# A change to a kernel

A Trainium2 kernel in raw Bass. Each change is traced through the code before it is run; then its result is given, and at the end why.

## The inputs

From the reference program:

~~~python
D_MODEL = 1024
BATCH = 1
SEQ = 512
DEPTH = 2
D_MIX = 1024
M_HEADS = 4
M_HEAD_DIM = 96
M_WIDTH = M_HEADS * M_HEAD_DIM
M_CHUNK = 128
CONV_WIDTH = 4
A_HEADS = 6
A_NOPE = 64
A_ROPE = 32
A_QK_DIM = A_NOPE + A_ROPE
A_V_DIM = 64
A_WIDTH = A_HEADS * A_V_DIM
A_Q_RANK = 256
A_KV_RANK = 128
ROPE_THETA = 10000.0
Q_BLOCK = 128
C_GROUPS = 4
C_GROUP_DIM = 64
C_WIDTH = C_GROUPS * C_GROUP_DIM
C_CHUNK = 128
IN_SIZES = (M_WIDTH, M_WIDTH, M_WIDTH, M_WIDTH, M_HEADS, M_HEADS,
            A_Q_RANK, A_KV_RANK, A_ROPE, C_WIDTH, C_WIDTH)
D_IN = 4 * M_WIDTH + 2 * M_HEADS + A_Q_RANK + A_KV_RANK + A_ROPE + 2 * C_WIDTH
N_GROUPS = 4
EXPERTS_PER_GROUP = 8
N_EXPERTS = N_GROUPS * EXPERTS_PER_GROUP
TOP_K = 2
D_EXPERT = 256
MOE_BLOCK = 256
EPS = 1e-6
N_MEM = 256
HEAD_DIM = 64
ROT_DIM = HEAD_DIM // 4
ROPE_THETA_2 = 500000.0
NEG_INF = -1e30
N_MIXERS = 3
A_HEADS_2 = D_MODEL // HEAD_DIM
A_WIDTH_2 = A_HEADS_2 * HEAD_DIM
A_PATTERNS = ((128, 1), (512, 4), (2048, 16))
def setup_inputs(seed=0):
    out = dict(first_inputs(seed))
    for name, value in second_inputs(seed + 1).items():
        if name != "x":
            out[name + "_2"] = value
    return out
def setup_inputs(seed=0):
    import zlib
    import numpy as np
    out = dict(_drawn_inputs(seed))
    spreads = {}
    factors = {'m_conv_b': 3.65,
     'a_q_norm': 4.406,
     'a_kv_norm': 2.764,
     'a_q_head_norm': 5.742,
     'a_k_head_norm': 4.276,
     'c_v_norm': 8.0,
     'c_b_s': 2.912,
     'ffn_norm': 3.095,
     'b_group': 8.0,
     'b_expert': 5.574,
     'b_lam_q1_2': 64.0,
     'b_lam_k1_2': 64.0,
     'b_lam_q2_2': 200.0,
     'b_lam_k2_2': 8.0,
     'mem_pre_g_2': 3.049,
     'ffn_post_g_2': 3.163,
     'b_sub_g_2': 19.262}
    for name, (base, spread) in spreads.items():
        noise = np.random.default_rng([zlib.crc32(name.encode()), seed]).standard_normal(out[name].shape)
        drawn = base * np.exp(spread * noise) if base else spread * noise
        out[name] = jnp.asarray(drawn.astype(out[name].dtype))
    for name, factor in factors.items():
        out[name] = (out[name] * factor).astype(out[name].dtype)
    return out
~~~

## The kernel

This version passes the check below. Parts that the changes do not touch are left out, as marked.

~~~python
import concourse.bass as bass
from concourse import mybir
from contextlib import ExitStack
P = 128
D = 1024
S = 512
TT = S // P
KC = D // P
LAYERS = 2
BANK = 512
EPS = 1e-6
M_HEADS, M_DIM = 4, 96
# ... lines 13 to 60 left out
def program(nc, a):
# ... lines 62 to 66 left out
    with ctx:
# ... lines 68 to 85 left out
        ps = ctx.enter_context(nc.psum_tensor("ps", [P, 8, BANK], f32))
# ... lines 87 to 151 left out
        def take(engine, what, n=1):
# ... lines 153 to 1600 left out
        UNITS = KC * TT
        def dilated_pe(pe):
# ... lines 1603 to 1633 left out
            def output(n):
                c, t = divmod(n, TT)
                pe.wait_ge(l_probT_act, n + 1)
                pe.wait_ge(l_probT_dve, n + 1)
                if t == 0 and c:
                    pe.wait_ge(l_out_read, c)
                for s in range(TT):
                    for j in range(2):
                        at = 2 * D + c * P + j * HD
                        m = T.matmul(ps[j * HD:(j + 1) * HD, 6, t * P:(t + 1) * P], qkv[:, s, at:at + HD],
                                     l_probT[n % 4][:, j, s, :], start=s == 0, stop=s == TT - 1)
                m.then_inc(l_out, 1)
            turn_q(0)
            turn_k(0)
            for i in range(UNITS + 3):
                if i < UNITS:
                    scores(i)
                if 0 <= i - 2 < UNITS:
# ... lines 1652 to 1656 left out
                if 0 <= i - 3 < UNITS:
                    output(i - 3)
        def dilated_dve(dve):
# ... lines 1660 to 1683 left out
            for i in range(UNITS + 2):
                if i < UNITS:
                    masked(i)
                if 0 <= i - 1 < UNITS:
# ... lines 1688 to 1690 left out
                if 0 <= i - 2 < UNITS:
                    copy_probs(i - 2)
        def dilated_act(act):
# ... lines 1694 to 1709 left out
            def finish(c):
                act.wait_ge(l_out, (c + 1) * TT)
                A.activation(featv[:, c, :], ps[:, 6, :], ACT.Copy).then_inc(l_out_read, 1)
            queries(0)
            for i in range(UNITS + 3):
                if i < UNITS:
# ... lines 1716 to 1718 left out
                if 0 <= i - 2 < UNITS:
                    copy_probs(i - 2)
                if i >= 6 and i % TT == 2:
                    finish(i // TT - 1)
        def dilated_pool(pool):
            for n in range(UNITS):
                pool.wait_ge(l_inverted, n + 1)
                for j in range(2):
                    op = G.tensor_scalar(l_prob[n % 4][:, j, :], l_prob[n % 4][:, j, :], l_rinv[:, n % 4, j:j + 1], 1.0,
                                         ALU.mult, ALU.mult)
                op.then_inc(l_scaled, 1)
        def dilated(name, eng, l):
            if name == "pe":
                reads_settled(name, eng)
                eng.wait_ge(rotated, l + 1)
                mix_settled(name, eng, l)
                dilated_pe(eng)
            if name == "dve":
                eng.wait_ge(par2_loaded[1], 32)
                dilated_dve(eng)
            if name == "act":
                dilated_act(eng)
            if name == "pool":
                dilated_pool(eng)
        neg_lam = stat[:, 200:201]
        d_qT, d_kT = [view(tmp, i * 1024, S) for i in range(2)], [view(tmp, i * 1024 + 512, S) for i in range(2)]
        d_prob = [view(tmp, 2048 + i * 1024, 2, S) for i in range(4)]
        d_diff = [view(tmp, 6144 + i * 512, S) for i in range(2)]
        d_probT = [view(tmp, 7168 + i * 512, TT, P) for i in range(3)]
        d_junk = [view(tmp, 8704 + i * P, P) for i in range(6)]
        d_nmax, d_rsum, d_rinv = view(stat, 0, 4, 2), view(stat, 8, 4, 2), view(stat, 16, 4, 2)
        d_plain, d_small = view(stat, 32, 2, TT), view(stat, 40, 2, TT)
        d_roots, d_large, d_fits, d_factor = (view(stat, 48 + 16 * i, 2, 2, TT) for i in range(4))
        Q0, U0 = KC, UNITS
        def differential_pe(pe, l):
            def turn_q(c):
                if c:
                    pe.wait_ge(l_kT_ready, Q0 + c)
                if c >= 5:
                    pe.wait_ge(d_outT, c - 4)
                for t in range(TT):
                    m = T.transpose(ps[:, 7, t * P:(t + 1) * P], qkv[:, t, c * P:(c + 1) * P], ident)
                m.then_inc(l_q_turned, 1)
            def turn_k(c):
                pe.wait_ge(l_qT_ready, Q0 + c + 1)
                for t in range(TT):
                    m = T.transpose(ps[:, 7, t * P:(t + 1) * P], qkv[:, t, D + c * P:D + (c + 1) * P], ident)
                m.then_inc(l_k_turned, 1)
            def turn_out(c):
                pe.wait_ge(d_out_scaled, c + 1)
                pe.wait_ge(l_kT_ready, Q0 + min(c + 5, KC))
                if c:
                    pe.wait_ge(d_outT, c)
                for t in range(TT):
                    m = T.transpose(ps[:, 7, t * P:(t + 1) * P], qkv[:, t, c * P:(c + 1) * P], ident)
                m.then_inc(d_out_turned, 1)
            def scores(n):
                c, t = divmod(n, TT)
                if t == 0:
                    pe.wait_ge(l_kT_ready, Q0 + c + 1)
                if n >= 2:
                    pe.wait_ge(l_probs, U0 + n - 1)
                for j in range(2):
                    h = slice(j * HD, (j + 1) * HD)
                    m = T.matmul(ps[:, (n % 2) * 2 + j, :], d_qT[c % 2][h, t * P:(t + 1) * P], d_kT[c % 2][h, :],
                                 start=True, stop=True)
                m.then_inc(l_scores, 1)
            def turn_diff(n):
                pe.wait_ge(d_mixed, n + 1)
                if n:
                    pe.wait_ge(d_probT_ready, n)
                for s in range(TT):
                    m = T.transpose(ps[:, 4, s * P:(s + 1) * P], d_diff[n % 2][:, s * P:(s + 1) * P], ident)
                m.then_inc(d_turned, 1)
            def output(n):
                c, t = divmod(n, TT)
                pe.wait_ge(d_probT_ready, n + 1)
                if n >= 2:
                    pe.wait_ge(d_read, n - 1)
                for s in range(TT):
                    m = T.matmul(ps[:, 5 + n % 2, 0:P], d_probT[n % 3][:, s, :], qkv[:, s, 2 * D + c * P:2 * D + (c + 1) * P],
                                 start=s == 0, stop=s == TT - 1)
# ... lines 1801 to 1811 stand in the diff
                    turn_k(i // TT + 1)
                if i % TT == 0 and i >= 16:
                    turn_out(i // TT - 4)
                if 0 <= i - 3 < UNITS:
                    turn_diff(i - 3)
                if i >= UNITS:
# ... lines 1818 to 1824 stand in the diff
                pe.wait_ge(d_outT, c + 1)
                if c < KC - 1:
                    for t in range(TT):
                        out_products(pe, t, (c,))
        def differential_dve(dve, l):
            def keys(c):
                dve.wait_ge(l_k_turned, Q0 + c + 1)
                if c >= 2:
                    dve.wait_ge(l_scores, U0 + (c - 1) * TT)
                V.tensor_copy(d_kT[c % 2], ps[:, 7, :]).then_inc(l_kT_ready, 1)
            def maximum(n):
                dve.wait_ge(l_scores, U0 + n + 1)
                if n >= 4:
                    dve.wait_ge(l_probs, U0 + n - 3)
                V.tensor_reduce(d_nmax[:, n % 4, :], ps[:, (n % 2) * 2:(n % 2) * 2 + 2, :], AX.X, ALU.max,
                                negate=True).then_inc(d_max, 1)
            def invert(n):
                dve.wait_ge(l_probs, U0 + n + 1)
                if n >= 4:
                    dve.wait_ge(d_weighed, n - 3)
                V.reciprocal(d_rinv[:, n % 4, :], d_rsum[:, n % 4, :]).then_inc(l_inverted, 1)
            def mixed(n):
                dve.wait_ge(d_weighed, n + 1)
                if n >= 2:
                    dve.wait_ge(d_turned, n - 1)
                V.scalar_tensor_tensor(out=d_diff[n % 2], in0=d_prob[n % 4][:, 0, :], scalar=d_rinv[:, n % 4, 0:1],
                                       in1=d_prob[n % 4][:, 1, :], op0=ALU.mult, op1=ALU.add).then_inc(d_mixed, 1)
            def finish(n):
                c, t = divmod(n, TT)
                dve.wait_ge(l_out, U0 + n + 1)
                V.tensor_copy(qkv[:, t, c * P:(c + 1) * P], ps[:, 5 + n % 2, 0:P]).then_inc(d_read, 1)
            def square_sum(n):
                c, t = divmod(n, TT)
                o = qkv[:, t, c * P:(c + 1) * P]
                dve.wait_ge(d_read, n + 1)
                V.tensor_scalar(d_junk[n % 2], o, 1e15, -1e15, ALU.min, ALU.max)
                dve.drain()
                V.tensor_tensor_reduce(out=d_junk[4 + n % 2], in0=d_junk[n % 2], in1=d_junk[n % 2], scale=1.0, scalar=0.0, op0=ALU.mult, op1=ALU.add,
                                       accum_out=d_plain[:, c % 2, t:t + 1])
            def chunk_sums(c):
                k = c % 2
                if c >= 2:
                    dve.wait_ge(d_out_scaled, c - 1)
                dve.drain()
                V.tensor_scalar(d_roots[:, k, 0, :], d_plain[:, k, :], 1.0 / P, None, ALU.mult)
                dve.wait_ge(d_squared, (c + 1) * TT)
                V.tensor_scalar(d_large[:, k, 0, :], d_small[:, k, :], 2.0 ** -60, None, ALU.is_ge)
                V.tensor_scalar(d_fits[:, k, 0, :], d_small[:, k, :], 2.0 ** -4, 2.0 ** -66, ALU.is_lt, ALU.mult)
# ... lines 1873 to 1879 stand in the diff
                    keys(i // TT + 1)
                if 0 <= i - 1 < UNITS:
# ... lines 1882 to 1893 stand in the diff
                if c >= 2:
                    act.wait_ge(l_scores, U0 + (c - 1) * TT)
                A.activation(d_qT[c % 2], ps[:, 7, :], ACT.Copy, scale=float(HD) ** -0.5).then_inc(l_qT_ready, 1)
            def expo(n):
                act.wait_ge(d_max, n + 1)
                if n >= 4:
                    act.wait_ge(d_mixed, n - 3)
                for j in range(2):
                    op = A.activation(d_prob[n % 4][:, j, :], ps[:, (n % 2) * 2 + j, :], ACT.Exp, bias=d_nmax[:, n % 4, j:j + 1],
                                      accum_out=d_rsum[:, n % 4, j:j + 1])
                op.then_inc(l_probs, 1)
            def copy_diff(n):
                act.wait_ge(d_turned, n + 1)
                if n >= 3:
                    act.wait_ge(l_out, U0 + n - 2)
                A.activation(d_probT[n % 3], ps[:, 4, :].rearrange("p (s q) -> p s q", s=TT), ACT.Copy).then_inc(d_probT_ready, 1)
            def square(n):
                c, t = divmod(n, TT)
                act.wait_ge(d_read, n + 1)
                if t == 0 and c >= 2:
                    act.wait_ge(d_sums, c - 1)
                if n >= 2:
                    act.wait_ge(d_squared, n - 1)
                A.activation(d_junk[2 + n % 2], qkv[:, t, c * P:(c + 1) * P], ACT.Square, scale=2.0 ** -66,
                             accum_out=d_small[:, c % 2, t:t + 1]).then_inc(d_squared, 1)
            def copy_out(c):
# ... lines 1920 to 1934 stand in the diff
                copy_out(c)
        def differential_pool(pool):
            def weigh(n):
                pool.wait_ge(l_inverted, U0 + n + 1)
                G.tensor_tensor(out=d_rinv[:, n % 4, 1:2], in0=neg_lam, in1=d_rinv[:, n % 4, 1:2], op=ALU.mult)
                pool.drain()
                G.tensor_scalar(d_prob[n % 4][:, 1, :], d_prob[n % 4][:, 1, :], d_rinv[:, n % 4, 1:2], 1.0,
                                ALU.mult, ALU.mult).then_inc(d_weighed, 1)
            def roots(c):
                k = c % 2
                plain = d_roots[:, k, 0, :]
                pool.wait_ge(d_sums, c + 1)
                G.tensor_scalar(plain, plain, EPS, None, ALU.add)
                pool.drain()
                both = d_roots[:, k].rearrange("p a t -> p (a t)")
                G.tensor_tensor(out=both, in0=both, in1=bcast(stat[:, 255:256], [P, 2 * TT]), op=ALU.pow)
            def choose_root(c):
                k = c % 2
                plain, far, factor = d_roots[:, k, 0, :], d_roots[:, k, 1, :], d_factor[:, k, 0, :]
                pool.drain()
                G.tensor_tensor(out=far, in0=far, in1=d_fits[:, k, 0, :], op=ALU.mult)
                pool.drain()
                G.tensor_tensor(out=far, in0=far, in1=plain, op=ALU.subtract)
                pool.drain()
                G.tensor_tensor(out=far, in0=far, in1=d_large[:, k, 0, :], op=ALU.mult)
                pool.drain()
                G.tensor_tensor(out=factor, in0=plain, in1=far, op=ALU.add)
            def scale_out(c):
                k = c % 2
                pool.drain()
                for t in range(TT):
                    o = qkv[:, t, c * P:(c + 1) * P]
                    m = G.tensor_scalar(o, o, d_factor[:, k, 0, t:t + 1], 1.0 - LAM_INIT, ALU.mult, ALU.mult)
                m.then_inc(d_out_scaled, 1)
            pool.wait_ge(lam_ready, 1)
# ... lines 1970 to 1981 stand in the diff
                scale_out(c)
        def difference_weight(name, eng):
            lam = p2(1, "lam").rearrange("p (a w) -> p a w", a=4)
            pair = stat[:, 201:203]
            if name == "dve":
                V.tensor_tensor(lam[:, 0, :], lam[:, 0, :], lam[:, 1, :], ALU.mult)
                V.tensor_tensor(lam[:, 2, :], lam[:, 2, :], lam[:, 3, :], ALU.mult)
                eng.drain()
                V.tensor_reduce(stat[:, 201:202], lam[:, 0, :], AX.X, ALU.add)
                V.tensor_reduce(stat[:, 202:203], lam[:, 2, :], AX.X, ALU.add).then_inc(lam_sums, 1)
            if name == "act":
                eng.wait_ge(lam_sums, 1)
                A.activation(pair, pair, ACT.Exp).then_inc(lam_exps, 1)
            if name == "dve":
                eng.wait_ge(lam_exps, 1)
                V.tensor_tensor(neg_lam, stat[:, 202:203], stat[:, 201:202], ALU.subtract)
                eng.drain()
                V.tensor_scalar(neg_lam, neg_lam, -LAM_INIT, None, ALU.add).then_inc(lam_ready, 1)
        def differential(name, eng, l):
            if name == "pe":
                reads_settled(name, eng)
                eng.wait_ge(rotated, l + 1)
                mix_settled(name, eng, l)
                differential_pe(eng, l)
            if name == "dve":
                differential_dve(eng, l)
            if name == "act":
                differential_act(eng, l)
            if name == "pool":
                differential_pool(eng)
        LO, HI = slice(0, S // 2), slice(S // 2, S)
        LOW_K, HIGH_K = slice(0, KC // 2), slice(KC // 2, KC)
        quarters = [view(wk, i * 256, 256) for i in range(8)] + [view(rows, i * 256, 256) for i in range(4)]
        feat_diff = [view(big, i * 1024, KC // 2, 256) for i in range(4)]
        w_sum = [[view(big, 4096 * (1 + b) + i * 1024, KC // 2, 256) for i in range(4)] for b in range(2)]
        mix_feat_sum = [view(tmp, i * 1024, KC // 2, 256) for i in range(4)]
        mix_w_diff = [view(tmp, 4096 + i * 1024, KC // 2, 256) for i in range(4)]
        mix_staged = [view(tmp, 8192 + i * 256, 256) for i in range(8)]
        STAGES = ("mix", "query", "gate", "down")
        FAST = {"mix": 10, "query": 2, "gate": FC - 2, "down": 4}
        UP_FULL, SILU = {k: 7 for k in STAGES}, {"mix": 3, "query": 3, "gate": 5, "down": 5}
        HIDDEN, ADDED = {"mix": 4, "query": 4, "gate": 6, "down": 4}, {k: 3 for k in STAGES}
        SUMS = {"mix": 6, "query": 2, "gate": FC // 2, "down": DOWN_SLOTS}
        def stage_base(per, halves, l, stage):
            each = [per[k] * FAST[k] // halves for k in STAGES]
            return l * sum(each) + sum(each[:STAGES.index(stage)])
        def g_full(stage, l, n, i):
            return LAYERS * PAIRS + stage_base(UP_FULL, 2, l, stage) + 7 * (n // 2) + 4 * (n % 2) + i + 1
        def g_act(stage, l, n, i):
            return LAYERS * PAIRS + stage_base(SILU, 1, l, stage) + SILU[stage] * n + i + 1
        def g_dve(stage, l, n, i):
            return LAYERS * PAIRS + stage_base(HIDDEN, 1, l, stage) + HIDDEN[stage] * n + i + 1
        def g_pool(stage, l, n, i):
            return stage_base(ADDED, 1, l, stage) + 3 * n + i + 1
        def g_sums(stage, l, b):
            return l * sum(SUMS.values()) + sum(SUMS[k] for k in STAGES[:STAGES.index(stage)]) + b + 1
        def form_differences(dve, b11, b12, b21, b22, into):
            t1, t2, t3, t4 = into
            V.tensor_tensor(t1, b12, b11, ALU.subtract)
            V.tensor_tensor(t3, b22, b12, ALU.subtract)
            dve.drain()
            V.tensor_tensor(t2, b22, t1, ALU.subtract)
            dve.drain()
            return V.tensor_tensor(t4, b21, t2, ALU.subtract)
        def form_sums(dve, a11, a12, a21, a22, into):
            s1, s2, s3, s4 = into
            V.tensor_tensor(s1, a21, a22, ALU.add)
            V.tensor_tensor(s3, a11, a21, ALU.subtract)
            dve.drain()
            V.tensor_tensor(s2, s1, a11, ALU.subtract)
            dve.drain()
            return V.tensor_tensor(s4, a12, s2, ALU.subtract)
        def differences(dve, w, into):
            lo, hi = w[:, LOW_K, :], w[:, HIGH_K, :]
            form_differences(dve, lo[:, :, LO], lo[:, :, HI], hi[:, :, LO], hi[:, :, HI], into).then_inc(blocks_summed, 1)
        def sums(dve, w, into):
            lo, hi = w[:, LOW_K, :], w[:, HIGH_K, :]
            form_sums(dve, lo[:, :, LO], hi[:, :, LO], lo[:, :, HI], hi[:, :, HI], into).then_inc(blocks_summed, 1)
        def weight_sums(dve, n, w, b):
            dve.wait_ge(w_loaded[n % 2], 16 * (n // 2 + 1))
# ... lines 2062 to 2242 left out
        def out_products(pe, t, ks):
            for k in ks:
                assert k == begun["next"][t]
                m = T.matmul(begun["banks"][t], featv[:, k, t * P:(t + 1) * P], begun["w"][:, k, :], start=k == 0, stop=k == KC - 1)
                begun["next"][t] = k + 1
            return m
        def out_projection(name, eng, l, post, nxt, attended=False):
# ... lines 2250 to 2256 left out
            for half in range(2):
# ... lines 2258 to 2263 left out
                for t in range(TT):
                    if name == "pe" and going:
                        out_products(eng, t, range(begun["next"][t], KC)).then_inc(bank_full, 1)
# ... lines 2267 to 2392 left out
        def memory_attention_pe(pe, l):
# ... lines 2394 to 2409 left out
            def output(h):
                pe.wait_ge(x_probT, u0 + (h + 1) * TT)
                if h >= 2:
                    pe.wait_ge(x_out_read, h0 + h - 1)
                for j in range(2):
                    for s in range(MT):
                        m = T.matmul(ps[:, 4 + 2 * (h % 2) + j, :], m_v[:, s, h * X_DIM + j * P:h * X_DIM + (j + 1) * P],
                                     x_probTs[h % 2][:, s, :], start=s == 0, stop=s == MT - 1)
                m.then_inc(x_out, 1)
# ... lines 2419 to 2421 left out
            for i in range(X_UNITS + 3):
# ... lines 2423 to 2428 left out
                if i == X_UNITS:
# ... lines 2430 to 2432 left out
                    out_products(pe, 0, range(4))
                    out_products(pe, 1, range(4))
                if i == X_UNITS + 1:
                    pe.wait_ge(x_out_read, h0 + 3)
                    out_products(pe, 0, (4, 5))
                    out_products(pe, 2, range(6))
                if i >= 6 and i % TT == 2:
                    output(i // TT - 1)
                if i == X_UNITS + 2:
                    out_products(pe, 1, (4, 5))
                    out_products(pe, 3, range(6))
# ... lines 2444 to 2460 left out
        def memory_attention_act(act, l):
# ... lines 2462 to 2475 left out
            def finish(h):
                act.wait_ge(x_out, h0 + h + 1)
                A.activation(featv[:, 2 * h:2 * h + 2, :], ps[:, 4 + 2 * (h % 2):6 + 2 * (h % 2), :], ACT.Copy).then_inc(x_out_read, 1)
            for i in range(X_UNITS + 4):
# ... lines 2480 to 2483 left out
                if i >= 7 and i % TT == 3:
                    finish(i // TT - 1)
# ... lines 2486 to 2693 left out
        def down_outputs(name, eng, l, half, sets, end, buf, post, y0, j0, nxt):
# ... lines 2695 to 2710 left out
            def square(g):
                n = 2 * half + g
                for i in range(2):
                    tile = 2 * g + i
                    if i:
                        eng.wait_ge(hidden_ready, g_dve("down", l, n, D_C21))
                        eng.wait_ge(outer_added, g_pool("down", l, n, D_C22))
                        eng.wait_ge(silu_ready, g_act("down", l, n, D_SQUARE))
                    else:
                        eng.wait_ge(hidden_ready, g_dve("down", l, n, D_C12))
                        if n:
                            eng.wait_ge(silu_ready, g_act("down", l, n - 1, D_SQUARE + 1))
                    A.activation(view(par[l], PAR2["mix_post"][0] + 1536, 512), buf[:, tile, cols], ACT.Square, scale=float(D) ** -0.5,
                                 accum_out=y_ss(y0 + tile)[:, half:half + 1]).then_inc(silu_ready, 1)
# ... lines 2725 to 2772 left out
            if name == "act":
                copy_plain(0)
                copy_outer(0)
                square(0)
# ... lines 2777 to 2783 left out
                square(1)
# ... lines 2785 to 2908 left out
        def run(name, eng):
# ... lines 2910 to 2955 left out
            for l in range(LAYERS):
                mix_projection(name, eng, l)
                if l == 0:
                    dilated(name, eng, l)
                    qkv_free[0] = (l_out, UNITS)
# ... lines 2961 to 2976 left out
        d_out_turned, d_outT = sem("d_out_turned"), sem("d_outT")
# ... lines 2978 to 3157 left out
~~~

## The check

Each version is built for the chip and then run in the instruction-level simulator with its race detector on. The run must end, and the outputs must be finite and agree with the reference within bounds. A version can fail by a data race, a semaphore race, a deadlock, NaN or inf, wrong values, a read of memory that it has not written, or a refusal by the build. The simulator fills memory that was never written with NaN and refuses most reads of bytes that still belong to an earlier tile.

## Change 1, to the kernel above

~~~diff
--- before.py
+++ after.py
@@ -1801,11 +1801,11 @@
                 m.then_inc(l_out, 1)
             turn_q(0)
             turn_k(0)
-            for i in range(UNITS + 4):
+            for i in range(UNITS + 5):
                 if i < UNITS:
                     scores(i)
-                if 0 <= i - 4 < UNITS:
-                    output(i - 4)
+                if 0 <= i - 5 < UNITS:
+                    output(i - 5)
                 if i % TT == 1 and i // TT + 1 < KC:
                     turn_q(i // TT + 1)
                 if i % TT == 2 and i // TT + 1 < KC:
@@ -1818,7 +1818,8 @@
                     if i == UNITS:
                         pe.wait_ge(l_probs, U0 + UNITS)
                         out_begin(pe)
-                    out_products(pe, i - UNITS, range(4))
+                    if i < UNITS + TT:
+                        out_products(pe, i - UNITS, range(4))
             for c in range(4, KC):
                 if c > 4:
                     turn_out(c)
@@ -1873,7 +1874,7 @@
                 V.tensor_scalar(d_roots[:, k, 1, :], d_small[:, k, :], 2.0 ** -60, 1.0 / P, ALU.max, ALU.mult)
                 dve.drain().then_inc(d_sums, 1)
             keys(0)
-            for i in range(UNITS + 6):
+            for i in range(UNITS + 7):
                 if i < UNITS:
                     maximum(i)
                 if i % TT == 2 and i // TT + 1 < KC:
@@ -1882,12 +1883,12 @@
                     invert(i - 1)
                 if 0 <= i - 2 < UNITS:
                     mixed(i - 2)
-                if 0 <= i - 5 < UNITS:
-                    finish(i - 5)
                 if 0 <= i - 6 < UNITS:
-                    square_sum(i - 6)
-                if i >= 9 and (i - 6) % TT == 3:
-                    chunk_sums((i - 6) // TT)
+                    finish(i - 6)
+                if 0 <= i - 7 < UNITS:
+                    square_sum(i - 7)
+                if i >= 10 and (i - 7) % TT == 3:
+                    chunk_sums((i - 7) // TT)
         def differential_act(act, l):
             def queries(c):
                 act.wait_ge(l_q_turned, Q0 + c + 1)
@@ -1920,15 +1921,15 @@
                 act.wait_ge(d_out_turned, c + 1)
                 A.activation(featv[:, c, :], ps[:, 7, :], ACT.Copy, scale=p2(l, "sub_g")).then_inc(d_outT, 1)
             queries(0)
-            for i in range(UNITS + 10):
+            for i in range(UNITS + 7):
                 if i < UNITS:
                     expo(i)
                 if i % TT == 1 and i // TT + 1 < KC:
                     queries(i // TT + 1)
                 if 0 <= i - 3 < UNITS:
                     copy_diff(i - 3)
-                if 0 <= i - 6 < UNITS:
-                    square(i - 6)
+                if 0 <= i - 7 < UNITS:
+                    square(i - 7)
                 if i % TT == 0 and 16 <= i <= UNITS:
                     copy_out(i // TT - 4)
             for c in range(KC - 3, KC):
@@ -1970,12 +1971,13 @@
             for n in range(UNITS + 1):
                 if n < UNITS:
                     weigh(n)
-                if n >= 10 and n % TT == 2:
-                    roots((n - 10) // TT)
                 if n >= 11 and n % TT == 3:
-                    choose_root((n - 11) // TT)
+                    roots((n - 11) // TT)
                 if n >= 12 and n % TT == 0:
-                    scale_out((n - 12) // TT)
+                    choose_root((n - 12) // TT)
+                if n >= 13 and n % TT == 1:
+                    scale_out((n - 13) // TT)
+            scale_out(KC - 3)
             for c in range(KC - 2, KC):
                 roots(c)
                 choose_root(c)
~~~

### Trace

1. The diff, hunk by hunk.
 - PE loop: `range(UNITS + 4)` becomes `range(UNITS + 5)`, and `output` moves from lag 4 to lag 5. It touches PSUM banks 5/6, `d_probT`, `l_out`, `d_read`.
 - PE tail of the loop: `out_products(pe, i - UNITS, range(4))` gets the guard `i < UNITS + TT`.
 - DVE loop: 38 trips become 39. `finish` lags 6, `square_sum` 7, and `chunk_sums` starts at i = 10 (`qkv`, `d_read`, `d_plain`, `d_sums`).
 - ACT loop: 42 trips become 39, and `square` lags 7 (`d_small`, `d_squared`).
 - Pool loop: `roots`, `choose_root` and `scale_out` each start one n later, and `scale_out(KC - 3)` is added after the loop (`d_out_scaled`).

2. Constants: TT = 4, KC = 8, UNITS = 32. PE now runs i = 0..36, DVE and ACT 0..38, Pool n = 0..32.

3. Do the `d_probT` slots survive a later `output`? `copy_diff(n)` waits for `l_out, U0 + n - 2`, so `output(n - 3)` is complete before slot n % 3 is overwritten. Trip i = 10 of PE: `scores(10)`, `output(5)`, `turn_k(3)`, `turn_diff(7)`. `turn_diff(7)` waits for `d_probT_ready` 7, so for `copy_diff(6)`, which needs `output(3)`, issued at i = 8. The slots close.

4. Can the `d_read` wait block? `output(n)` at PE trip n + 5 waits for `d_read` n - 1, that is `finish(n - 2)` at DVE trip n + 4. That trip needs `scores(n + 4)` and `output(n - 2)`, both from earlier PE trips. No cycle is formed, and the first trips (n < 2) have no wait.

5. DVE coverage: `finish` runs i = 6..37, `square_sum` 7..38, and `chunk_sums` i = 10, 14, ..., 38 for c = 0..7. `chunk_sums(c)` at trip 4c + 10 waits for `d_squared` 4c + 4, from `square(4c + 3)` at ACT trip 4c + 10. That ACT trip needs `maximum(4c + 10)`, issued earlier in the same DVE trip, and `turn_diff(4c + 7)`, whose `mixed(4c + 7)` is at DVE trip 4c + 9. It closes. `chunk_sums(c)` also waits for `scale_out(c - 2)`, at Pool n = 4c + 5, well behind.

6. ACT coverage: `square(31)` falls at i = 38, the last trip, so shortening the loop loses nothing. `copy_out` runs at i = 16, 20, 24, 28, 32 for c = 0..4, bounded by `16 <= i <= UNITS`; the tail `range(KC - 3, KC)` does c = 5, 6, 7. Each chunk is copied once.

7. Pool coverage: `roots` at n = 11..31 gives c = 0..5, `choose_root` at n = 12..32 gives 0..5, and `scale_out` at n = 13..29 gives 0..4. The new line does 5, and the tail does 6 and 7. Each c is scaled once, after its root. `turn_out(0)` at PE i = 16 needs `scale_out(0)` at n = 13, which needs `invert(13)` at DVE trip 14; no part of that needs a later PE trip.

8. Guarded products: `out_products(pe, i - UNITS, range(4))` runs for t = 0..3 at i = 32..35, once each. At i = 32 `turn_out(4)` has already waited for `d_outT` 4, so feature chunks 0..3 exist. The guard keeps t = 4 out at i = 36. The bank choice in `out_begin` is among the left-out lines.

9. What else does the new trip i = 36 meet in the PE loop? `scores` is off, `output(31)` runs, and `turn_q` and `turn_k` are bounded by `i // TT + 1 < KC`. The next line is `if i % TT == 0 and i >= 16:` with `turn_out(i // TT - 4)`. It has no upper bound. 36 % 4 == 0 and 36 >= 16, so it calls `turn_out(5)`. The old loop ended at i = 35, so its last in-loop call was `turn_out(4)` at i = 32.

10. The tail after the loop is `for c in range(4, KC): if c > 4: turn_out(c)`, which calls `turn_out(5)` again. Calls are now 0, 1, 2, 3, 4, 5, 5, 6, 7: nine increments of `d_out_turned` against eight `copy_out`.

11. Can the first extra call hang? It waits for `d_out_scaled` 6 (Pool's `scale_out(5)`, after `chunk_sums(5)` at DVE trip 30), `l_kT_ready` Q0 + 8, and `d_outT` 5 (`copy_out(4)`, ACT i = 32). All arrive without later PE work, so it proceeds. It writes bank 7 and raises `d_out_turned` to 6.

12. Is the second `turn_out(5)` ordered with the copy? ACT's `copy_out(5)` waits for `d_out_turned, c + 1` = 6, met by the first call, and reads `ps[:, 7, :]`. On PE, c = 4 waits for `d_outT` 5, issues products, then the second `turn_out(5)` waits for `d_out_scaled` 6, `l_kT_ready` and `d_outT` 5. All are already met, and none says that `copy_out(5)` has finished (that would be `d_outT` 6). So PE writes bank 7 over all 128 partitions with nothing ordering it against ACT's read. The Trainium skill's PSUM page says that a TensorE write and a ScalarE read in one bank and quadrant must be semaphore-guarded; the hardware does not arbitrate them.

13. The shift continues. The second call makes `d_out_turned` 7, which is all that `copy_out(6)` needs. ACT may start `copy_out(6)` directly after `copy_out(5)`, while PE, released by `d_outT` 6, runs `turn_out(6)` into the same bank. Again nothing orders the two, and `copy_out(6)` can take chunk 5's transpose. Likewise `copy_out(7)` can be met by `turn_out(6)`. Wrong features would follow, later than the unordered accesses.

14. Weighing: slots, lags, counts and waits on DVE, ACT and Pool close, and no hang is found. The duplicate `turn_out(5)` happens on every schedule and leaves PE writes and ACT reads of bank 7 unordered; wrong values are a consequence behind it. The forecast is a data race on `ps[:, 7, :]`.

Verdict before the run: it fails with a data race (chance of passing: 3 in 100).

### Result

The version failed with a data race.

~~~text
PsumBankConflict: PSUM bank conflict (core 0): Activation READ(ps) and the earlier PE WRITE(ps) both use PSUM bank 7, partitions 0-31, and nothing orders them: the earlier instruction is PE instruction #5830 and engine Activation is only synchronized with PE instructions through #5822.
Prior Instruction I-8770 :  PE Matmult out=[dt.float32@ps_set+3968:[[4096, 128], [1, 128]]] in=[dt.float32@cst_set:[[3923, 128], [1, 128]], dt.float32@big_set+9856:[[12288, 128], [1, 128]]] start_tensor_calc=True stop_tensor_calc=True is_transpose=True tile_size=(128, 128) tile_position=(0, 0)  update:S[d_out_turned]++1
Current Instruction I-17526 : ACT Activation wait:S[d_out_turned]>=6 out=[dt.float32@ring_feat_set+10752:[[12288, 128], [1, 512]]] in=[dt.float32@ps_set+3584:[[4096, 128], [1, 512]], 0, dt.float32@par1_set+3096:[[3353, 128], [1, 1]], 0] func=ActivationFunctionType.Copy  update:S[d_outT]++1
~~~

## Trying a fix

Steps 9 to 12 found it. PE instruction #5830, a transpose raising d_out_turned, belongs to the second turn_out(5). ACT's read waits only for d_out_turned >= 6, which orders it through #5822, the first call. The in-loop call needs an upper bound at UNITS, leaving chunk 5 to the tail.

~~~diff
--- before.py
+++ after.py
@@ -1811,5 +1811,5 @@
                 if i % TT == 2 and i // TT + 1 < KC:
                     turn_k(i // TT + 1)
-                if i % TT == 0 and i >= 16:
+                if i % TT == 0 and 16 <= i <= UNITS:
                     turn_out(i // TT - 4)
                 if 0 <= i - 3 < UNITS:
~~~

The loop now calls turn_out for chunks 0 to 4 and the tail for 5 to 7: eight increments against eight copy_out, each transpose behind the previous copy through d_outT. output(31) still runs at i = 36. Pool scales chunk 5 after its loop without needing the PE tail, so no hang is expected. The remaining risk is the bank choice in the left-out out_begin, likely banks that output(31) does not use. Chance of passing: 93 in 100.

The patched version passed the check.

The run confirms that the bounded condition removes the conflict and that outputs agree with the reference; the patched version was not run on a chip. It cures the fault, adds no wait and gives up nothing of the change. ACT's `copy_out` already carries the same bound, and no other printed place needs it. The forecast's "likely banks" for `out_begin` rests on left-out lines; the passing run reports no conflict there.

## Why change 1 failed

The deciding rule is that PE's write and ACT's read of bank 7 must be ordered. The code does this through `d_outT`: `turn_out(c)` waits for `d_outT` c, the copy of chunk c - 1. That wait protects the bank only while each chunk is turned once: the second `turn_out(5)` also had to come after `copy_out(5)`, which is `d_outT` 6. Before change 1 the PE loop ended at i = 35, so the open condition never met 36. A run on a chip could go wrong too: the Trainium skill's PSUM page states that such an overlap raises an error and that the colliding read mostly gets wrong data.

The trace in hindsight. The forecast was right by the real cause. Steps 9, 10 and 12 decided it: the extra trip, the repeated call and the stale `d_outT` wait.

Step 5 is false for one chunk: "at Pool n = 4c + 5" gives 33 for c = 7, while Pool's loop ends at 32. That `scale_out(5)` is the call after the loop, and the wait still closes. Steps 4 and 5 also name needs past the last unit, such as `maximum(4c + 10)` for c = 6 and 7 and `scores(n + 4)` for n >= 28; no such calls exist, so those needs fall away.

Step 13's shifted counts follow from the code, but the run stopped at the first conflict and did not show the wrong values. The patched version has no such shift, since `turn_out` runs eight times.

To carry over. When a software-pipelined loop gains trips, evaluate every condition in its body at the new index, including those the diff leaves alone, and compare the calls with those made after the loop. A condition with only a lower bound may have relied on the old trip count.
